# A change to a kernel

A Trainium2 kernel in raw Bass. Each change is traced through the code before it is run; then its result is given, and at the end why.

## The inputs

From the reference program:

~~~python
D_MODEL = 1024
BATCH = 1
SEQ = 256
DEPTH = 2
EPS = 1e-6
RET_HEADS = 4
RET_DK = 128
RET_DV = 128
RET_CHUNK = 128
ROPE_BASE = 10000.0
DA_PATTERNS = ((128, 1), (512, 4), (2048, 16))
DA_HEADS_PER_GROUP = 4
DA_HEADS = DA_HEADS_PER_GROUP * len(DA_PATTERNS)
DA_DH = 64
ML_HEADS = 4
ML_DK = 64
ML_DV = 128
ML_CHUNK = 128
ML_CONV = 4
D_FF = 2816
N_EXPERTS = 8
TOP_K = 2
D_FF_EXPERT = 3584
SPLIT_SIZES = (RET_HEADS * RET_DK, RET_HEADS * RET_DK, RET_HEADS * RET_DV, RET_HEADS * RET_DV,
               DA_HEADS * DA_DH, DA_HEADS * DA_DH, DA_HEADS * DA_DH,
               ML_HEADS * ML_DK, ML_HEADS * ML_DK, ML_HEADS * ML_DV, ML_HEADS * ML_DV, ML_HEADS, ML_HEADS,
               D_MODEL, D_MODEL, D_MODEL)
P_IN = sum(SPLIT_SIZES)
kernel_name = 'hybrid_gated_retention_dilattn_mlstm_moe'
_drawn_inputs = setup_inputs
def setup_inputs(seed: int = 0) -> dict:
    key = jax.random.key(seed)
    ks = jax.random.split(key, 24)
    f32 = jnp.float32
    def nrm(k, shape, scale):
        return jax.random.normal(k, shape, f32) * scale
    n_dense = (DEPTH + 1) // 2
    n_moe = DEPTH // 2
    ret_w = RET_HEADS * RET_DV
    da_out = DA_HEADS_PER_GROUP * DA_DH
    ml_w = ML_HEADS * ML_DV
    return {
        'x': nrm(ks[0], (BATCH, SEQ, D_MODEL), 1.0),
        'norm1_w': 1.0 + nrm(ks[1], (DEPTH, D_MODEL), 0.05),
        'w_in': nrm(ks[2], (DEPTH, D_MODEL, P_IN), D_MODEL ** -0.5),
        'ret_norm_w': 1.0 + nrm(ks[3], (DEPTH, ret_w), 0.05),
        'da_q_norm_w': 1.0 + nrm(ks[4], (DEPTH, DA_DH), 0.05),
        'da_k_norm_w': 1.0 + nrm(ks[5], (DEPTH, DA_DH), 0.05),
        'ml_conv_w': nrm(ks[6], (DEPTH, ML_CONV, 2 * ML_HEADS * ML_DK), ML_CONV ** -0.5),
        'ml_i_bias': nrm(ks[7], (DEPTH, ML_HEADS), 0.1),
        'ml_f_bias': jnp.linspace(3.0, 6.0, ML_HEADS, dtype=f32)[None, :] + nrm(ks[8], (DEPTH, ML_HEADS), 0.1),
        'ml_norm_w': 1.0 + nrm(ks[9], (DEPTH, ml_w), 0.05),
        'w_br_ret': nrm(ks[10], (DEPTH, ret_w, D_MODEL), ret_w ** -0.5),
        'w_br_da': nrm(ks[11], (DEPTH, da_out, D_MODEL), da_out ** -0.5),
        'w_br_ml': nrm(ks[12], (DEPTH, ml_w, D_MODEL), ml_w ** -0.5),
        'w_out': nrm(ks[13], (DEPTH, D_MODEL, D_MODEL), D_MODEL ** -0.5),
        'norm2_w': 1.0 + nrm(ks[14], (DEPTH, D_MODEL), 0.05),
        'ffn_w_gate': nrm(ks[15], (n_dense, D_MODEL, D_FF), D_MODEL ** -0.5),
        'ffn_w_up': nrm(ks[16], (n_dense, D_MODEL, D_FF), D_MODEL ** -0.5),
        'ffn_w_down': nrm(ks[17], (n_dense, D_FF, D_MODEL), D_FF ** -0.5),
        'moe_w_router': nrm(ks[18], (n_moe, D_MODEL, N_EXPERTS), D_MODEL ** -0.5),
        'moe_b_router': nrm(ks[19], (n_moe, N_EXPERTS), 0.01),
        'moe_w_gate': nrm(ks[20], (n_moe, N_EXPERTS, D_MODEL, D_FF_EXPERT), D_MODEL ** -0.5),
        'moe_w_up': nrm(ks[21], (n_moe, N_EXPERTS, D_MODEL, D_FF_EXPERT), D_MODEL ** -0.5),
        'moe_w_down': nrm(ks[22], (n_moe, N_EXPERTS, D_FF_EXPERT, D_MODEL), D_FF_EXPERT ** -0.5),
    }
def setup_inputs(seed=0):
    import zlib
    import numpy as np
    out = dict(_drawn_inputs(seed))
    spreads = {}
    factors = {'da_q_norm_w': 7.983, 'da_k_norm_w': 4.295, 'ml_i_bias': 64.0, 'moe_b_router': 3.716}
    for name, (base, spread) in spreads.items():
        noise = np.random.default_rng([zlib.crc32(name.encode()), seed]).standard_normal(out[name].shape)
        drawn = base * np.exp(spread * noise) if base else spread * noise
        out[name] = __import__('jax').numpy.asarray(drawn.astype(out[name].dtype))
    for name, factor in factors.items():
        out[name] = (out[name] * factor).astype(out[name].dtype)
    return out
~~~

## The kernel

This version passes the check below. Parts that the changes do not touch are left out, as marked.

~~~python
from contextlib import ExitStack
import math
import numpy as np
import concourse.bass as bass
from concourse import mybir
F32 = mybir.dt.float32
F32R = mybir.dt.float32r
I32 = mybir.dt.int32
ALU = mybir.AluOpType
ACT = mybir.ActivationFunctionType
AX = mybir.AxisListType.X
P = 128
D = 1024
KD = D // P
S = 256
TT = S // P
DEPTH = 2
# ... lines 18 to 20 left out
NG = len(GROUPS)
# ... lines 22 to 24 left out
TAPS = 4
FF = 2816
NE, FE = 8, 3584
C = 512
SLOT = 4 * C
KH = KD // 2
# ... lines 31 to 55 left out
E_CHUNKS = FE // C
E_SLOTS = 6 * E_CHUNKS
F_TILES = TT * (F_CHUNKS + 1)
# ... lines 59 to 69 stand in the diff
PLACES = 14
USES = E_SLOTS // PLACES
P_TAIL, P_LANES, P_TURNED, P_TOKENS = 8, 9, 12, 13
CAP = P
def _raw_places():
    table, seen, held = {}, [0] * 6, [None] * 6
    for layer in range(DEPTH):
# ... lines 77 to 87 left out
    at = 0
# ... lines 89 to 97 left out
def build(nc, a):
    with ExitStack() as ctx:
# ... lines 100 to 103 left out
        def over(place, name, shape, dt, at=0):
            return nc.alloc_sbuf_tensor_at("sb_" + name, shape, dt, offset=home[place] + at)
# ... lines 106 to 119 left out
        w1 = sb("w1", [P, TT * D])
        w2 = sb("w2", [P, GH * BLK])
        w4a = sb("w4a", [P, 4, S + TAPS - 1])
# ... lines 123 to 125 left out
        root = sb("root", [P, 128])
        eid = sb("eid", [1, 16], I32)
        idx = sb("idx", [P, 12 + ITEMS], I32)
        ps = ctx.enter_context(nc.psum_tensor("ps", [P, 8, 512], F32))
        tok_rows = nc.dram_tensor("tok_rows_dram", [S, D], F32).ap()
        ml_rows = nc.dram_tensor("ml_rows_dram", [MH, S], F32).ap()
        out_rows = nc.dram_tensor("out_rows_dram", [ITEMS * P, D], F32).ap()
# ... lines 133 to 147 stand in the diff
            return small[:, SMALL[name][0] + at:SMALL[name][0] + at + n]
        zf = z[:, :, :].rearrange("p t n -> p (t n)")
        ident, tri, ones, iota = con("ident"), con("tri"), con("ones"), con("iota")
# ... lines 151 to 154 left out
        def stat(at, n):
            return st[:, at:at + n]
# ... lines 157 to 166 left out
        dtmp = stat(244, 8)
# ... lines 168 to 172 left out
        posx = stat(324, 16).rearrange("p (t n) -> p t n", t=TT)
        slotx, slotg, slott = (stat(c, 2 * TT).rearrange("p (c t) -> p c t", c=2) for c in (356, 360, 366))
        tokf, rest = stat(364, TT), stat(370, TT)
        cnt, big, rank = stat(372, 8), stat(380, 8), stat(388, 8)
        eidf = stat(396, 16)
        selx = stat(412, 8)
# ... lines 179 to 185 left out
        w1t = w1[:, :].rearrange("p (t n) -> p t n", t=TT)
# ... lines 187 to 196 left out
        pick = spare[:, SLOT + 2 * WIDE:SLOT + 2 * WIDE + TT * CAP].rearrange("p (t n) -> p t n", t=TT)
# ... lines 198 to 205 left out
        def ranked(at, n):
            return const[:, at_rank + at:at_rank + at + n]
        places_of = ranked(0, 2 * NE)
        room, runs, key = ranked(16, NE), ranked(24, NE), ranked(32, NE)
        fewer = ranked(40, (NE - 1) * (NE - 1)).rearrange("p (a b) -> p a b", b=NE - 1)
        order_all = ranked(92, NE)
        order = order_all[:, 1:]
# ... lines 213 to 219 stand in the diff
        few_x = const[:, at_few:at_few + KD * HC].rearrange("p (k n) -> p k n", k=KD)
# ... lines 221 to 267 left out
        router_mm, logit_sb, x_quarter, gather_pair = (
            sem(n) for n in ("router_mm", "logit_sb", "x_quarter", "gather_pair"))
        lg_mm, lg_e, lg_d, sel_ok, cnt_mm, rank_ok, route_ok = (
            sem(n) for n in ("lg_mm", "lg_e", "lg_d", "sel_ok", "cnt_mm", "rank_ok", "route_ok"))
        pick_ok, gather_mm, gt_hi, gt_lo, y_ok = (
            sem(n) for n in ("pick_ok", "gather_mm", "gt_hi", "gt_lo", "y_ok"))
        table_clear, table_zero, table_out, table_rows, slots_ok, tok_stored = (
            sem(n) for n in ("table_clear", "table_zero", "table_out", "table_rows", "slots_ok", "tok_stored"))
        idx_ok, tok_in, rows_filled, rows_out, passed, spread_t, spread_sb, last_y = (
            sem(n) for n in ("idx_ok", "tok_in", "rows_filled", "rows_out", "passed", "spread_t", "spread_sb", "last_y"))
        scat_mm, slot_in, row_sum = sem("scat_mm"), sem("slot_in"), sem("row_sum")
        pool_chain, late_pick, rest_ok = sem("pool_chain"), sem("late_pick"), sem("rest_ok")
        last_ok = sem("last_ok")
# ... lines 281 to 289 stand in the diff
            return r * ROUND + at
# ... lines 291 to 303 left out
        def wait_lo(eng, layer, phase, s, r=0):
            eng.wait_ge(split, number(layer, phase, s, r) + 1)
        def wait_split(eng, layer, phase, s, r=0):
# ... lines 307 to 314 left out
        def hi_of(act, layer, phase, s, r=0):
            act.wait_ge(raw_signal(layer, phase, s), raw_count(layer, phase, s, r))
            if number(layer, phase, s) >= RING_L:
                act.wait_ge(used, number(layer, phase, s, r) + 1 - RING_L)
            k, n, raw = lane(layer, phase, s), width(layer, phase, s), raw_slot(layer, phase, s)
            if phase == "A" and s // 2 - 1 == Q_THIN:
                raw = raw[:, 0:n].rearrange("p (k n) -> p k n", k=KH)
                hi = whi[:, k, 0:n + KH * GATES].rearrange("p (k n) -> p k n", k=KH)
                nc.scalar.activation(hi[:, :, 0:n // KH], raw, ACT.Copy)
                nc.scalar.activation(hi[:, :, n // KH:], gate_weights(layer, s), ACT.Copy).then_inc(hi_done, 1)
                return
            nc.scalar.activation(whi[:, k, 0:n], raw[:, 0:n], ACT.Copy).then_inc(hi_done, 1)
        def lo_of(dve, layer, phase, s, r=0):
# ... lines 328 to 369 left out
        def e_hi_of(act, s, b, f):
            act.wait_ge(*item_landed(s, b, f))
            if first_item(b) and s < RING_L:
                act.wait_ge(used, number(1, "B", s) + 1 - RING_L)
            elif first_item(b) and s == RING_L:
                wait_lo(act, 1, "A", A_SLOTS - 1)
            else:
                wait_used(act, 1, "B", e_freed(s), b * E_CHUNKS)
            nc.scalar.activation(e_lane(s), item_place(s), ACT.Copy).then_inc(hi_done, 1)
        def e_lo_of(dve, s, b):
            hi, lo = e_lane(s), low_place(s)
            dve.wait_ge(hi_done, number(1, "B", s, b * E_CHUNKS) + 1)
            nc.vector.tensor_tensor(lo, item_place(s), hi.bitcast(F32), ALU.subtract).then_inc(split, 1)
# ... lines 383 to 390 left out
        def wait_few(eng, s, n):
            eng.wait_ge(used_few, n * E_SLOTS + (s + 1))
        def wait_used(eng, layer, phase, s, r=0):
            eng.wait_ge(used, number(layer, phase, s, r) + 1)
# ... lines 395 to 421 left out
        def _(sp):
# ... lines 423 to 438 left out
            for layer in range(DEPTH):
# ... lines 440 to 496 left out
                else:
# ... lines 498 to 502 left out
                    def load_item(j, f, after_few=False):
                        e = expert(j)
                        for s in range(E_SLOTS):
                            if after_few and s < PLACES:
                                wait_few(sp, s + (E_SLOTS - PLACES), f - 1)
                            else:
                                wait_used(sp, 1, "B", s - PLACES, (j - f) * E_CHUNKS)
                            into(s, e)
# ... lines 511 to 520 stand in the diff
                            wait_lo(sp, 1, "A", S_BR + 6)
                        elif s == P_TAIL:
                            wait_lo(sp, 1, "A", S_BR + 7)
                        elif s == P_LANES:
                            wait_used(sp, 1, "A", A_SLOTS - 1)
# ... lines 526 to 548 stand in the diff
                    sp.wait_ge(x_end, 2 * t + h + 1)
                    sp.dma_start(dst[:, t, h * C:(h + 1) * C], x[:, t, h * C:(h + 1) * C]).then_inc(out_done, 16)
            sp.wait_ge(out_done, 2 * TT * 16)
        @block.gpsimd
        def _(pool):
# ... lines 554 to 587 left out
            for layer in range(DEPTH):
                inverse_root(rstd2, ss2, D, rstd_ok)
                if layer == 0:
                    pool.wait_ge(table_clear, 1)
                    pool.dma_start(table.rearrange("(p i) o -> p (i o)", i=ITEMS), idx_all).then_inc(table_zero, 16)
                inverse_root(drs, dss, DH, root_ok)
                if layer == 0:
                    for k in range((ITEMS - NE + 1) // TT):
                        pool.dma_start(out_rows[(NE - 1) * P + k * S:(NE - 1) * P + (k + 1) * S, :],
# ... lines 597 to 602 stand in the diff
                if layer == DEPTH - 1:
# ... lines 604 to 611 left out
            def link(ins):
                links[0] += 1
                ins.then_inc(pool_chain, 1)
                pool.wait_ge(pool_chain, links[0])
            rowx, item_ = lg, rtmp
            both = stat(268, 32).rearrange("p (c t n) -> p c t n", c=2, t=TT)
# ... lines 618 to 623 stand in the diff
# ... lines 624 to 652 left out
            pool.tensor_tensor(first_of[:, 1:], first_of[:, 1:], late_of[:, 1:], ALU.add)
# ... lines 654 to 660 stand in the diff
            link(pool.tensor_tensor(third[:, 1:], third[:, 1:], rank[:, NE - 1:NE].to_broadcast([P, NE - 1]), ALU.mult))
            pool.tensor_scalar(rank, rank, float(NE - 2), None, ALU.add)
# ... lines 663 to 668 stand in the diff
            link(pool.tensor_tensor(pos, pos, per_token(room), ALU.mult))
# ... lines 670 to 675 stand in the diff
            chosen(slott, item_)
# ... lines 677 to 682 left out
# ... lines 683 to 689 stand in the diff
                                           ALU.is_equal)
# ... lines 691 to 709 left out
# ... lines 710 to 723 stand in the diff
                pool.wait_ge(sem_, value)
                pool.sem_inc(passed, 1)
# ... lines 726 to 739 stand in the diff
            for j in range(NE - 2):
                if j in FEW_IDS:
                    store_few(j)
                else:
# ... lines 744 to 750 stand in the diff
                    pool.indirect_dma_start(rows_of[c][:, t, :], None, out_rows,
# ... lines 752 to 759 left out
        def _(pe):
# ... lines 761 to 764 left out
            def mm(out, l, r, start=True, stop=True):
                return nc.tensor.matmul(out, l, r, start=start, stop=stop)
# ... lines 767 to 809 left out
            for layer in range(DEPTH):
# ... lines 811 to 1109 left out
                for h in range(2):
                    if h == 0:
# ... lines 1112 to 1118 stand in the diff
                            if k > KH:
# ... lines 1120 to 1133 left out
                mm(ps[:, 1, NE:2 * NE], ones, rt[:, 0, :], start=False).then_inc(cnt_mm, 1)
                mm(ps[:, 3, 0:NE], ones, rt[:, 0, :], stop=False)
                mm(ps[:, 3, 0:NE], ones, rt[:, 1, :], start=False).then_inc(cnt_mm, 1)
                fill(5)
# ... lines 1138 to 1151 stand in the diff
                                        hi[:, kk, cols], lo[:, kk, cols], k == 0, k == KD - 1)
# ... lines 1153 to 1168 left out
                def e_down(s, b, ch, h, wide=True, first=False, last=False):
# ... lines 1170 to 1172 left out
                    for half in range(2):
                        for kk in range(2):
                            k = 2 * h + kk
                            m = mm3(ps[:, 2 + half, :], ahi_t[:, k, :], alo_t[:, k, :],
# ... lines 1177 to 1193 stand in the diff
                            m.then_inc(gather_mm, 1)
# ... lines 1195 to 1199 left out
                def scatter():
                    pe.wait_ge(spread_sb, 1)
                    pe.wait_ge(last_y, 1)
                    for t in range(TT):
                        for c in range(2):
                            rows_c = slice(c * HC, (c + 1) * HC)
                            mm(ps[:, 4 + 2 * t + c, :], spread[rows_c, t * P:(t + 1) * P],
                               ysb[rows_c, 0:C]).then_inc(scat_mm, 1)
                def few_product(s, j, n, b, bank, wide, first=False):
# ... lines 1209 to 1215 stand in the diff
                            for c in range(2):
# ... lines 1217 to 1234 left out
                def few_down(s, n, b, ch, h, wide=True, first=False, last=False):
# ... lines 1236 to 1239 left out
                    for kk in range(2):
                        part, k = (h // 2, h % 2 * 2 + kk) if wide else (h, kk)
# ... lines 1242 to 1245 left out
                def few_item(j, n, b, more=True):
# ... lines 1247 to 1252 stand in the diff
                        few_turn(n0 + 2 * w - 2)
                        few_up(s + 4, j, n, b, n0 + 2 * w)
                        for h in range(4):
# ... lines 1256 to 1262 stand in the diff
                        few_down(36, n, b, n0 + 4, h)
# ... lines 1264 to 1268 left out
                def item(j, b):
# ... lines 1270 to 1282 left out
                    e_up(34, b, n0 + 6, wide=False)
# ... lines 1284 to 1309 stand in the diff
# ... lines 1310 to 1321 left out
            for layer in range(DEPTH):
# ... lines 1323 to 1472 left out
# ... lines 1473 to 1487 stand in the diff
# ... lines 1488 to 1521 left out
                act.wait_ge(rstd_ok, 2 * DEPTH)
                nc.scalar.activation(w1t[:, 1, :], x[:, 1, :], ACT.Copy, scale=rstd2[:, 1:2]).then_inc(tok_ok, 1)
# ... lines 1524 to 1537 stand in the diff
# ... lines 1538 to 1548 left out
                def item(j, b, f):
# ... lines 1550 to 1564 left out
# ... lines 1565 to 1580 stand in the diff
# ... lines 1581 to 1587 left out
                def few_turned_last(ch):
                    act.wait_ge(a_t, ch + (F_TILES + 1))
                    nc.scalar.activation(few_t[1][:, 0, :], ps[:, 6, 0:P], ACT.Copy).then_inc(a_hi, 1)
                def few_item(j, n):
                    n0 = j * E_CHUNKS
                    few_silu(3, n, n0)
                    few_silu(11, n, n0 + 2)
                    few_turned(n0)
                    few_silu(23, n, n0 + 4)
                    few_turned(n0 + 2)
                    few_silu(33, n, n0 + 6, wide=False)
                    few_turned(n0 + 4)
                def edge(j, b, f):
                    wait_used(act, 1, "B", 35, b * E_CHUNKS)
                    gathered_hi(j + 1)
                    for s in range(3):
                        e_hi_of(act, s, b + 1, f)
                    y_out(E_SLOTS - 1, b, j, f)
                    e_hi_of(act, 3, b + 1, f)
                def edge_to_few(j, b, f):
                    few_tokens(j + 1)
                    y_out(E_SLOTS - 1, b, j, f)
                def few_edge(j, n, b):
                    gathered_hi(j + 1)
                    few_turned_last(j * E_CHUNKS + 6)
                    for s in range(2):
                        e_hi_of(act, s, b, n + 1)
                    wait_few(act, E_SLOTS - 1, n)
                    act.wait_ge(rows_out, (j + n) * 16)
# ... lines 1617 to 1645 stand in the diff
            V = nc.vector
            chained = [0]
            def link(ins):
                chained[0] += 1
                ins.then_inc(dve_chain, 1)
                dve.wait_ge(dve_chain, chained[0])
# ... lines 1652 to 1679 left out
            for layer in range(DEPTH):
# ... lines 1681 to 1996 left out
                def route_constants():
# ... lines 1998 to 2003 left out
# ... lines 2004 to 2021 stand in the diff
# ... lines 2022 to 2105 left out
                link(V.scalar_tensor_tensor(out=posx[:, :, 0:NE], in0=ps[:, 1, 0:16].rearrange("p (t n) -> p t n", t=TT),
# ... lines 2107 to 2113 stand in the diff
                link(V.scalar_tensor_tensor(out=key, in0=cnt, scalar=float(NE), in1=iota[:, 0:NE], op0=ALU.mult,
                                            op1=ALU.add))
                others = [P, NE - 1, NE - 1]
# ... lines 2117 to 2122 stand in the diff
                    dve.wait_ge(a_t, ch + F_TILES)
                    V.tensor_tensor(in_banks(e_act, wide), in_banks(e_sil, wide), banks_of(4 if wide else 1, wide),
                                    ALU.mult).then_inc(a_ok, 2 if wide else 1)
                def e_turned(ch, wide=True):
                    each = 2 if wide else 1
                    dve.wait_ge(a_hi, ch + (F_TILES + each))
# ... lines 2129 to 2140 stand in the diff
                    dve.wait_ge(slot_in, 2 * TT * 16)
# ... lines 2142 to 2145 left out
                def item(j, b):
# ... lines 2147 to 2165 left out
# ... lines 2166 to 2173 stand in the diff
                            m.then_inc(gt_lo, 1)
# ... lines 2175 to 2185 left out
                def few_turned_last(ch):
                    dve.wait_ge(a_t, ch + (F_TILES + 1))
                    V.tensor_copy(few_t[1][:, 1, :], ps[:, 7, 0:P]).then_inc(a_lo, 1)
                def few_item(j, n, more=True):
                    n0 = j * E_CHUNKS
                    few_mult(7, n, n0)
                    few_turned(n0)
                    few_mult(15, n, n0 + 2)
                    few_turned(n0 + 2)
                    if not more:
                        add_rows(0)
                    few_mult(27, n, n0 + 4)
                    few_turned(n0 + 4)
                    if not more:
                        dve.wait_ge(row_sum, TT)
                        add_rows(1)
                    few_mult(35, n, n0 + 6, wide=False)
                    few_turned_last(n0 + 6)
                def edge_item(j, b):
# ... lines 2205 to 2231 stand in the diff
                        dve.wait_ge(scat_mm, 2 * t + c + 1)
# ... lines 2233 to 2294 left out
~~~

## The check

Each version is built for the chip and then run in the instruction-level simulator with its race detector on. The run must end, and the outputs must be finite and agree with the reference within bounds. A version can fail by a data race, a semaphore race, a deadlock, NaN or inf, wrong values, a read of memory that it has not written, or a refusal by the build. The simulator fills memory that was never written with NaN and refuses most reads of bytes that still belong to an earlier tile.

## Change 1, to the kernel above

~~~diff
--- before.py
+++ after.py
@@ -59,11 +59,12 @@
 F_SUMS = 2 * TT * F_CHUNKS
 E_SUMS = 2 * TT
 ROT_STEPS = 4
-EXTRA = TT * S // P - 1
+EXTRA = TT * S // P
 ITEMS = NE + EXTRA
 FEW = 3
+SMALL_ITEMS = FEW + 1
 ORDER_OF = (0, 3, 4, 1, 5, 6)
-FEW_IDS = (1, 4)
+FEW_IDS = (0, 1, 4)
 WIDE = 2 * C
 HC = P // 2
 E_LANES = tuple(s % 4 for s in range(4)) + tuple(s % 3 for s in range(6)) + tuple(s % 4 for s in range(E_SLOTS - 10))
@@ -133,15 +134,15 @@
         table = nc.dram_tensor("table_dram", [ITEMS * P, 1], I32).ap()
         whi4 = over("ringa0", "whi4", [P, SLOT], F32R)
         wlo4 = over("ringa1", "wlo4", [P, SLOT], F32R)
-        low_w = over("w1", "low_w", [P, SLOT], F32R, at=4 * D)
+        low_w = over("w1", "low_w", [P, SLOT], F32R, at=8 * D)
         low_masks = over("const", "low_masks", [P, SLOT], F32R, at=4 * CONST["decay"][0])
         low_z = over("z", "low_z", [P, RING_B + 1, SLOT], F32R)
         last_rows = over("whi", "last_rows", [P, 2, TT, D], F32)
         raw_wlo = over("wlo", "raw_wlo", [P, RING_L, SLOT], F32)
-        ysb = over("w4a", "ysb", [P, D], F32)
+        ysb = over("w1", "ysb", [P, D], F32, at=16 * D)
         spread = over("rows", "spread", [P, S], F32)
         raw_hlo = over("hlo", "raw_hlo", [P, SLOT], F32)
-        raw_w = over("w1", "raw_w", [P, SLOT], F32, at=4 * D)
+        raw_w = over("w1", "raw_w", [P, SLOT], F32, at=8 * D)
         def con(name):
             return const[:, CONST[name][0]:CONST[name][1]]
         def par(name, at, n=1):
@@ -213,7 +214,7 @@
         at_sel = CONST["sel"][0]
         known = const[:, at_sel:at_sel + len(ORDER_OF) * NE].rearrange("p (i n) -> p i n", n=NE)
         order_of = stat(440, len(ORDER_OF))
-        late_of, third, back = ranked(324, NE), ranked(332, NE), ranked(340, NE)
+        late_of, third, back = ranked(344, NE), ranked(352, NE), ranked(360, NE)
         sums = ranked(100, 3 * 2 * NE).rearrange("p (s n) -> p s n", n=2 * NE)
         found = ranked(148, ITEMS * 2 * NE).rearrange("p (i n) -> p i n", n=2 * NE)
         at_few = at_decay + TT * D
@@ -281,9 +282,11 @@
         used_few = sem("used_few")
         def first_item(j):
             return isinstance(j, int) and j == 0
+        def first_large(j):
+            return isinstance(j, int) and j == 2
         def gathered(j, k):
-            if first_item(j):
-                return ps[:, 4 + k // 2, k % 2 * P:(k % 2 + 1) * P]
+            if isinstance(j, int) and j < 2:
+                return ps[:, 3, k * HC:(k + 1) * HC] if j else ps[:, 4 + k // 2, k % 2 * HC:(k % 2 + 1) * HC]
             return ps[:, 4 + k // KH, k % KH * P:(k % KH + 1) * P]
         def number(layer, phase, s, r=0):
             at = layer * (A_SLOTS + F_SLOTS) + (A_SLOTS if phase == "B" else 0) + s
@@ -511,10 +514,12 @@
                     def load_few(j, n, b):
                         e = expert(j)
                         for s in range(E_SLOTS):
-                            if s < PLACES:
+                            if s >= PLACES:
+                                wait_few(sp, s - PLACES, n)
+                            elif isinstance(n, int) and n == 1:
+                                wait_few(sp, s + (E_SLOTS - PLACES), 0)
+                            else:
                                 wait_used(sp, 1, "B", s - PLACES, b * E_CHUNKS)
-                            else:
-                                wait_few(sp, s - PLACES, n)
                             into(s, e)
                     for s in range(1, E_SLOTS):
                         if s == 6:
@@ -526,23 +531,22 @@
                         elif s == P_TURNED:
                             sp.wait_ge(router_mm, 1)
                         elif s == P_TOKENS:
-                            sp.wait_ge(gather_mm, 2)
-                            sp.wait_ge(tok_stored, 16)
+                            sp.wait_ge(lg_mm, 1)
                         elif s >= PLACES:
-                            wait_used(sp, 1, "B", s - PLACES)
+                            wait_few(sp, s - PLACES, 0)
                         into(s, 0)
                     sp.wait_ge(route_ok, 1)
-                    load_few(1, 0, 1)
-                    load_item(2, 1, after_few=True)
-                    load_item(3, 1)
-                    load_few(4, 1, 3)
-                    load_item(5, 2, after_few=True)
+                    load_few(1, 1, 0)
+                    load_item(2, 2, after_few=True)
+                    load_item(3, 2)
+                    load_few(4, 2, 2)
+                    load_item(5, 3, after_few=True)
                     sp.wait_ge(last_ok, 1)
                     last = sp.value_load(eid[0:1, 14:15], min_val=NE - 1, max_val=ITEMS - 1)
                     with sp.Fori(NE - 2, last) as j:
-                        load_item(j, 2)
-                    before_last = sp.value_load(eid[0:1, 13:14], min_val=NE - FEW, max_val=ITEMS - FEW)
-                    load_few(last, 2, before_last)
+                        load_item(j, 3)
+                    before_last = sp.value_load(eid[0:1, 13:14], min_val=NE - SMALL_ITEMS, max_val=ITEMS - SMALL_ITEMS)
+                    load_few(last, 3, before_last)
             dst = a["out"].rearrange("b (t p) d -> p (b t) d", p=P)
             for t in range(TT):
                 for h in range(2):
@@ -597,6 +601,9 @@
                                        a["x"].rearrange("b s d -> (b s) d")).then_inc(rows_filled, 16)
                     pool.dma_start(out_rows[P:(NE - 1) * P, :].rearrange("(n u p) d -> u n p d", u=6, p=HC)[1],
                                    a["x"].rearrange("b (n p) d -> (b n) p d", p=HC)[0:FEW - 1]).then_inc(rows_filled, 16)
+                    for r0, n in ((HC, HC), ((ITEMS - 1) * P, P)):
+                        pool.dma_start(out_rows[r0:r0 + n, :],
+                                       a["x"].rearrange("b s d -> (b s) d")[0:n, :]).then_inc(rows_filled, 16)
                 inverse_root(rrs, rss, RDV, root_ok)
                 spread_rows(layer)
                 inverse_root(mrs, mss, MDV, root_ok)
@@ -618,6 +625,7 @@
             pos = root[:, 0:16].rearrange("p (t n) -> p t n", t=TT)
             part = root[:, 16:48].rearrange("p (c t n) -> p c t n", c=2, t=TT)
             late, early = root[:, 48:50], root[:, 50:52]
+            beyond, twice = root[:, 60:62].unsqueeze(2), root[:, 62:63]
             term = root[:, 52:60].rearrange("p (a c t) -> p a c t", a=2, c=2)
             per_token = lambda v: v.unsqueeze(1).to_broadcast([P, TT, NE])
             per_choice = lambda v: v.unsqueeze(1).to_broadcast([P, 2, TT, NE])
@@ -654,7 +662,9 @@
             link(pool.tensor_tensor(runs[:, 1:], runs[:, 1:], back[:, 1:], ALU.mult))
             link(pool.tensor_tensor(first_of[:, 1:], first_of[:, 1:], runs[:, 1:], ALU.subtract))
             link(pool.tensor_tensor(big, cnt, room, ALU.subtract))
+            link(pool.tensor_scalar(twice, big[:, 0:1], CAP + 0.5, None, ALU.is_gt))
             link(pool.tensor_scalar(big, big, 0.5, None, ALU.is_gt))
+            link(pool.tensor_tensor(big[:, 0:1], big[:, 0:1], twice, ALU.add))
             link(pool.tensor_tensor(sums[:, 1, NE:], big, sums[:, 0, NE - 1:2 * NE - 1], ALU.add))
             link(pool.tensor_tensor(sums[:, 2, NE:], sums[:, 1, NE:], sums[:, 1, NE - 2:2 * NE - 2], ALU.add))
             link(pool.tensor_tensor(rank, sums[:, 2, NE:], sums[:, 2, NE - 4:2 * NE - 4], ALU.add))
@@ -663,6 +673,7 @@
             link(pool.tensor_tensor(first_of[:, 1:], first_of[:, 1:], third[:, 1:], ALU.add))
             pool.tensor_tensor(pos, posx, per_token(room), ALU.subtract)
             link(pool.tensor_tensor(selx, rank, first_of, ALU.subtract))
+            link(pool.tensor_tensor(selx[:, 0:1], selx[:, 0:1], twice, ALU.subtract))
             link(pool.tensor_scalar(pos, pos, -0.5, None, ALU.is_gt))
             link(pool.tensor_tensor(item_, pos, per_token(selx), ALU.mult))
             link(pool.tensor_tensor(item_, item_, per_token(first_of), ALU.add))
@@ -670,6 +681,8 @@
             link(pool.tensor_tensor(pos, posx, pos, ALU.subtract))
             link(pool.tensor_scalar(rowx, item_, float(CAP), None, ALU.mult))
             link(pool.tensor_tensor(rowx, rowx, pos, ALU.add))
+            link(pool.tensor_scalar(beyond, pos[:, :, 0:1], CAP - 0.5, 1.0 - CAP * ITEMS, ALU.is_gt, ALU.mult))
+            link(pool.tensor_tensor(item_[:, :, 0:1], item_[:, :, 0:1], beyond, ALU.add))
             link(pool.tensor_scalar(pos, pos, float(ITEMS), None, ALU.mult))
             link(pool.tensor_tensor(item_, pos, item_, ALU.add))
             chosen(slotg, rowx)
@@ -683,7 +696,7 @@
             pool.tensor_copy(idx[:, 6:6 + 2 * TT], slott.rearrange("p c t -> p (c t)")).then_inc(slots_ok, 1)
             link(pool.tensor_scalar(rest[:, 0:1], rank[:, NE - 1:NE], float(CAP), float(CAP), ALU.mult, ALU.add))
             link(pool.tensor_tensor(tokf, slotx[:, 1, :], rest[:, 0:1].to_broadcast([P, TT]), ALU.subtract))
-            pool.wait_ge(gather_mm, 2)
+            pool.wait_ge(gather_mm, 4)
             for t in range(TT):
                 for half in range(2):
                     m = pool.tensor_scalar(pick[:, t, half * HC:(half + 1) * HC], iota[:, 0:HC], tokf[:, t:t + 1], None,
@@ -710,14 +723,14 @@
             for n in (8, 4, 2):
                 link(pool.tensor_tensor(found[:, :, 0:n], found[:, :, 0:n], found[:, :, n:2 * n], ALU.add))
             pool.tensor_scalar(eidf[:, 14:15], rank[:, NE - 1:NE], 1.0, None, ALU.add)
-            pool.tensor_scalar(eidf[:, 13:14], rank[:, NE - 1:NE], float(FEW - 2), None, ALU.subtract)
+            pool.tensor_scalar(eidf[:, 13:14], rank[:, NE - 1:NE], float(SMALL_ITEMS - 2), None, ALU.subtract)
             link(pool.tensor_tensor(eidf[:, 0:ITEMS].unsqueeze(2), found[:, :, 0:1], found[:, :, 1:2], ALU.add))
             pool.tensor_copy(eid[:, 1 + n_known:], eidf[0:1, 1 + n_known:]).then_inc(last_ok, 1)
             pool.wait_ge(table_out, 2 * TT * 16)
             pool.dma_start(idx_all, table.rearrange("(p i) o -> p (i o)", i=ITEMS)).then_inc(table_rows, 16)
             pool.wait_ge(table_rows, 16)
             pool.wait_ge(tok_stored, 16)
-            pool.wait_ge(rows_filled, (ITEMS - NE + 1) // TT * 16 + 16)
+            pool.wait_ge(rows_filled, (ITEMS - NE + 1) // TT * 16 + 3 * 16)
             pool.wait_ge(last_ok, 1)
             last = pool.value_load(eid[0:1, 14:15], min_val=NE - 1, max_val=ITEMS - 1)
             def wait_then(sem_, value):
@@ -726,14 +739,16 @@
             def fetch_next(j):
                 wait_then(gather_mm, j * 2 + 2)
                 pool.tensor_copy(idx_now, idx[:, bass.ds(j + 13, 1)]).then_inc(idx_ok, 1)
-                wait_then(idx_ok, j + 1)
+                wait_then(idx_ok, j)
                 pool.indirect_dma_start(tok, None, tok_rows, at_rows(idx_now)).then_inc(tok_in, 16)
-                wait_then(y_ok, j + 1)
             def store(j):
                 fetch_next(j)
+                wait_then(y_ok, j + 1)
                 pool.dma_start(out_rows[bass.ds(j * P, P), :], ysb[:, :]).then_inc(rows_out, 16)
             def store_few(j):
-                fetch_next(j)
+                if j > 0:
+                    fetch_next(j)
+                wait_then(y_ok, j + 1)
                 for c in range(2):
                     pool.dma_start(out_rows[bass.ds(j * P, HC), c * C:(c + 1) * C],
                                    ysb[c * HC:(c + 1) * HC, 0:C]).then_inc(rows_out, 16)
@@ -744,7 +759,7 @@
                     store(j)
             with pool.Fori(NE - 2, last) as j:
                 store(j)
-            wait_then(rows_out, last * 16 + (FEW - 1) * 16)
+            wait_then(rows_out, last * 16 + (SMALL_ITEMS - 1) * 16)
             wait_then(gather_mm, last * 2 + 2)
             for c in range(2):
                 for t in range(TT):
@@ -1112,7 +1127,6 @@
                         pe.wait_ge(ht_lo, 4 * (3 * layer + 2) + 2)
                     else:
                         turn_rest()
-                        wait_lo(pe, 1, "B", 0)
                         fill(14)
                     for k in range(KH * h, KH * h + KH):
                         if h == 1 and k % 2 == 0:
@@ -1138,14 +1152,12 @@
                 def e_product(s, b, bank, wide, item=None):
                     kn = 2 if wide else KH
                     for q in range(KD // kn):
-                        if item is not None and not first_item(item) and q * kn % KH == 0:
-                            pe.wait_ge(gt_lo, item * 2 + (2 + q * kn // KH + 1))
+                        if item is not None and q * kn % KH == 0:
+                            pe.wait_ge(gt_lo, item * 2 + (q * kn // KH + 1))
                         wait_lo(pe, 1, "B", s + q, b * E_CHUNKS)
                         hi, lo = (w.rearrange("p (k n) -> p k n", k=kn) for w in (e_lane(s + q), low_place(s + q)))
                         for kk in range(kn):
                             k = q * kn + kk
-                            if first_item(item) and k % 2 == 0:
-                                pe.wait_ge(gt_lo, k // 2 + 1)
                             for c in range(2 if wide else 1):
                                 cols = slice(c * C, (c + 1) * C)
                                 m = mm3(ps[:, bank + c, :], tok_hi[:, k, :], tok_lo[:, k, :],
@@ -1177,17 +1189,18 @@
                                     hi[:, kk, half * C:(half + 1) * C], lo[:, kk, half * C:(half + 1) * C],
                                     first and k == 0, last and k == 3)
                     m.then_inc(used, 1)
-                def gather():
-                    pe.wait_ge(pick_ok, 1)
+                def gather(j):
+                    pe.wait_ge(pick_ok, j + 1)
                     for k in range(KD):
                         for t in range(TT):
-                            m = mm(gathered(0, k), w1t[:, t, k * P:(k + 1) * P], pick[:, t, :], start=t == 0, stop=t == 1)
+                            m = mm(gathered(j, k), w1t[:, t, k * P:(k + 1) * P], pick[:, t, j * HC:(j + 1) * HC],
+                                   start=t == 0, stop=t == 1)
                         if k == KD - 1:
                             m.then_inc(gather_mm, 2)
-                        elif k % 2 == 1:
+                        elif j == 0 and k % 2 == 1:
                             m.then_inc(gather_pair, 1)
                 def turn_gathered(n):
-                    pe.wait_ge(tok_in, n * 16)
+                    pe.wait_ge(tok_in, (n - 1) * 16)
                     for k in range(KD):
                         m = turn(gathered(n, k), tok[:, k * P:(k + 1) * P])
                         if k % KH == KH - 1:
@@ -1209,7 +1222,7 @@
                     kn, cols = (2, C) if wide else (KH, C // 2)
                     for q in range(KD // kn):
                         if first and q * kn % KH == 0:
-                            pe.wait_ge((gt_hi, gt_lo)[q * kn // KH], j * 2 + 4)
+                            pe.wait_ge((gt_hi, gt_lo)[q * kn // KH], j * 2 + 2)
                         pe.wait_ge(*item_landed(s + q, b, n))
                         w = item_place(s + q).rearrange("p (k n) -> p k n", k=kn)
                         for kk in range(kn):
@@ -1247,6 +1260,8 @@
                     n0 = j * E_CHUNKS
                     few_gate(0, j, n, b, n0, first=True)
                     few_up(4, j, n, b, n0)
+                    if first_item(j):
+                        gather(1)
                     for w in range(1, 3):
                         s = (0, 8, 20)[w]
                         few_gate(s, j, n, b, n0 + 2 * w)
@@ -1256,7 +1271,7 @@
                             few_down(s + 8, n, b, n0 + 2 * w - 2, h, first=w == 1)
                     few_gate(32, j, n, b, n0 + 6, wide=False)
                     few_turn(n0 + 4)
-                    if more:
+                    if more and not first_item(j):
                         turn_gathered(j + 1)
                     few_up(34, j, n, b, n0 + 6, wide=False)
                     for h in range(2):
@@ -1284,26 +1299,26 @@
                     for h in range(2):
                         e_down(36, b, n0 + 4, h)
                     e_turn(n0 + 6, wide=False)
-                    if first_item(j):
+                    if first_large(j):
                         turn_picks()
                     for h in range(2, 4):
                         e_down(36, b, n0 + 4, h)
                     for h in range(2):
                         e_down(40, b, n0 + 6, h, wide=False, last=True)
                 pe.wait_ge(tok_ok, TT)
-                gather()
-                item(0, 0)
-                few_item(1, 0, 1)
-                item(2, 1)
-                item(3, 2)
-                few_item(4, 1, 3)
-                item(5, 3)
+                gather(0)
+                few_item(0, 0, 0)
+                few_item(1, 1, 0)
+                item(2, 0)
+                item(3, 1)
+                few_item(4, 2, 2)
+                item(5, 2)
                 pe.wait_ge(last_ok, 1)
                 last = pe.value_load(eid[0:1, 14:15], min_val=NE - 1, max_val=ITEMS - 1)
                 with pe.Fori(NE - 2, last) as j:
-                    item(j, j - 2)
-                before_last = pe.value_load(eid[0:1, 13:14], min_val=NE - FEW, max_val=ITEMS - FEW)
-                few_item(last, 2, before_last, more=False)
+                    item(j, j - 3)
+                before_last = pe.value_load(eid[0:1, 13:14], min_val=NE - SMALL_ITEMS, max_val=ITEMS - SMALL_ITEMS)
+                few_item(last, 3, before_last, more=False)
                 scatter()
         @block.scalar
         def _(act):
@@ -1473,15 +1488,13 @@
                 for half in range(2):
                     turned_hi(3 * layer + 1, yt_turned, 4 * layer, None, (2 * half, 2 * half + 1))
                     hi_of(act, layer, "A", S_BR + 7 + half)
-                first_hi = (lambda s: hi_of(act, 0, "B", s)) if layer == 0 else (lambda s: e_hi_of(act, s, 0, 0))
-                first_hi(0)
+                if layer == 0:
+                    hi_of(act, 0, "B", 0)
                 turned_hi(3 * layer + 2, ht_turned, 8 * layer + 4, norm2, (0, 1))
-                first_hi(1)
                 if layer == 0:
-                    first_hi(2)
+                    hi_of(act, 0, "B", 1)
+                    hi_of(act, 0, "B", 2)
                 turned_hi(3 * layer + 2, ht_turned, 8 * layer + 4, norm2, (2, 3))
-                if layer > 0:
-                    first_hi(2)
                 if layer == 0:
                     def f_silu(s, i, r=0, n=C):
                         wait_used(act, 0, "B", s, r)
@@ -1524,14 +1537,11 @@
                 act.wait_ge(lg_d, 1)
                 nc.scalar.activation(v12[:, :, 2:3], v12[:, :, 2:3], ACT.Exp).then_inc(lg_e, 1)
                 def gathered_hi(n):
-                    part = 2 if first_item(n) else KH
                     for k in range(KD):
-                        if first_item(n) and k % part == 0 and k < KD - part:
-                            act.wait_ge(gather_pair, k // part + 1)
-                        elif k % part == 0:
-                            act.wait_ge(gather_mm, 2 if first_item(n) else n * 2 + k // part + 1)
+                        if k % KH == 0:
+                            act.wait_ge(gather_mm, n * 2 + k // KH + 1)
                         m = nc.scalar.activation(tok_hi[:, k, :], gathered(n, k), ACT.Copy, scale=par("norm2", KD + k))
-                        if k % part == part - 1:
+                        if k % KH == KH - 1:
                             m.then_inc(gt_hi, 1)
                 def e_silu(s, b, ch, wide=True):
                     wait_used(act, 1, "B", s, b * E_CHUNKS)
@@ -1565,16 +1575,25 @@
                     highs(37, 40)
                     e_turned(n0 + 6, wide=False)
                     highs(41, 41)
-                    if first_item(j):
+                    if first_large(j):
                         act.wait_ge(spread_t, 1)
                         nc.scalar.activation(spread[:, :], ps[:, 7, 0:S], ACT.Copy).then_inc(spread_sb, 1)
                 def few_tokens(j):
-                    act.wait_ge(gather_mm, j * 2 + 1)
+                    if not first_item(j):
+                        act.wait_ge(gather_mm, j * 2 + 1)
                     for k in range(KH):
+                        if first_item(j) and k % 2 == 0:
+                            act.wait_ge(gather_pair, k // 2 + 1)
                         m = nc.scalar.activation(few_x[:, k, :], gathered(j, k)[:, 0:HC], ACT.Copy,
                                                  scale=par("norm2", KD + k))
                         if k % 2 == 1:
                             m.then_inc(gt_hi, 1)
+                def few_to_few(j, n):
+                    wait_few(act, 35, n)
+                    few_tokens(j + 1)
+                    few_turned_last(j * E_CHUNKS + 6)
+                    wait_few(act, E_SLOTS - 1, n)
+                    nc.scalar.activation(ysb[:, 0:C], ps[:, 2, :], ACT.Copy).then_inc(y_ok, 1)
                 def few_silu(s, n, ch, wide=True):
                     cols = C if wide else C // 2
                     wait_few(act, s, n)
@@ -1617,29 +1636,29 @@
                     nc.scalar.activation(ysb[:, 0:C], ps[:, 2, :], ACT.Copy).then_inc(y_ok, 1)
                     for s in range(2, 4):
                         e_hi_of(act, s, b, n + 1)
-                gathered_hi(0)
-                e_hi_of(act, 3, 0, 0)
-                item(0, 0, 0)
-                edge_to_few(0, 0, 0)
-                few_item(1, 0)
-                few_edge(1, 0, 1)
-                item(2, 1, 1)
-                edge(2, 1, 1)
-                item(3, 2, 1)
-                edge_to_few(3, 2, 1)
-                few_item(4, 1)
-                few_edge(4, 1, 3)
-                item(5, 3, 2)
+                few_tokens(0)
+                few_item(0, 0)
+                few_to_few(0, 0)
+                few_item(1, 1)
+                few_edge(1, 1, 0)
+                item(2, 0, 2)
+                edge(2, 0, 2)
+                item(3, 1, 2)
+                edge_to_few(3, 1, 2)
+                few_item(4, 2)
+                few_edge(4, 2, 2)
+                item(5, 2, 3)
                 act.wait_ge(last_ok, 1)
                 last = act.value_load(eid[0:1, 14:15], min_val=NE - 1, max_val=ITEMS - 1)
                 with act.Fori(NE - 2, last) as j:
-                    edge(j - 1, j - 3, 2)
-                    item(j, j - 2, 2)
-                edge_to_few(last - 1, last - 3, 2)
-                few_item(last, 2)
+                    edge(j - 1, j - 4, 3)
+                    item(j, j - 3, 3)
+                before_last = act.value_load(eid[0:1, 13:14], min_val=NE - SMALL_ITEMS, max_val=ITEMS - SMALL_ITEMS)
+                edge_to_few(last - 1, before_last - 1, 3)
+                few_item(last, 3)
                 few_turned_last(last * E_CHUNKS + 6)
-                wait_few(act, E_SLOTS - 1, FEW - 1)
-                act.wait_ge(rows_out, last * 16 + (FEW - 1) * 16)
+                wait_few(act, E_SLOTS - 1, SMALL_ITEMS - 1)
+                act.wait_ge(rows_out, last * 16 + (SMALL_ITEMS - 1) * 16)
                 nc.scalar.activation(ysb[:, 0:C], ps[:, 2, :], ACT.Copy).then_inc(last_y, 1)
         @block.vector
         def _(dve):
@@ -2004,18 +2023,19 @@
                     V.memset(sums[:, :, :], 0.0)
                     V.memset(places_of[:, 0:1], 0.0)
                     V.memset(order_all[:, 0:1], -1.0)
-                    V.memset(room[:, 0:1], float(CAP))
+                    V.memset(room[:, 0:1], float(HC))
                 x_add(0)
-                first_lo = (lambda s: lo_of(dve, 0, "B", s)) if layer == 0 else (lambda s: e_lo_of(dve, s, 0))
-                first_lo(0)
-                if layer == DEPTH - 1:
+                if layer == 0:
+                    lo_of(dve, 0, "B", 0)
+                else:
                     route_constants()
                 turned_lo(3 * layer + 2, norm2, (0, 1))
-                first_lo(1)
+                if layer == 0:
+                    lo_of(dve, 0, "B", 1)
                 x_add(1)
                 total()
                 if layer == 0:
-                    first_lo(2)
+                    lo_of(dve, 0, "B", 2)
                 turned_lo(3 * layer + 2, norm2, (2, 3))
                 if layer == 0:
                     def lo_(s, r=0):
@@ -2107,7 +2127,7 @@
                                             scalar=1000.0, in1=rt, op0=ALU.add, op1=ALU.mult))
                 link(V.tensor_scalar(posx[:, :, 0:NE], posx[:, :, 0:NE], 1000.0, None, ALU.subtract))
                 for t in range(TT):
-                    m = V.tensor_scalar(pick[:, t, :], iota, posx[:, t, 0:1], None, ALU.is_equal)
+                    m = V.tensor_scalar(pick[:, t, 0:HC], iota[:, 0:HC], posx[:, t, 0:1], None, ALU.is_equal)
                 m.then_inc(pick_ok, 1)
                 dve.wait_ge(cnt_mm, 2)
                 link(V.tensor_copy(cnt, ps[:, 3, 0:NE]))
@@ -2117,6 +2137,14 @@
                 link(V.tensor_tensor(fewer, key[:, 1:].unsqueeze(1).to_broadcast(others),
                                      key[:, 1:].unsqueeze(2).to_broadcast(others), ALU.is_lt))
                 V.tensor_reduce(order, fewer, AX, ALU.add).then_inc(rank_ok, 1)
+                dve.wait_ge(rank_ok, 1)
+                fewest, at_fewest, pos_fewest = dtmp, stat(196, 16).rearrange("p (t n) -> p t n", t=TT), stat(220, TT)
+                link(V.tensor_scalar(fewest, order_all, 0.0, None, ALU.is_equal))
+                link(V.tensor_tensor(at_fewest, posx[:, :, 0:NE], fewest.unsqueeze(1).to_broadcast([P, TT, NE]), ALU.mult))
+                link(V.tensor_reduce(pos_fewest, at_fewest, AX, ALU.add))
+                for t in range(TT):
+                    m = V.tensor_scalar(pick[:, t, HC:], iota[:, 0:HC], pos_fewest[:, t:t + 1], None, ALU.is_equal)
+                m.then_inc(pick_ok, 1)
                 def e_mult(s, b, ch, wide=True):
                     wait_used(dve, 1, "B", s, b * E_CHUNKS)
                     dve.wait_ge(silu, ch + (F_TILES + (2 if wide else 1)))
@@ -2129,12 +2157,11 @@
                     minus_hi(turned_blocks(alo_t, wide), banks_of(6, wide), None,
                              turned_blocks(ahi_t, wide)).then_inc(a_lo, each)
                 def e_lo_tokens(j):
-                    part = 2 if first_item(j) else KH
                     for k in range(KD):
-                        if k % part == 0:
-                            dve.wait_ge(gt_hi, k // part + 1 if first_item(j) else j * 2 + (2 + k // part + 1))
+                        if k % KH == 0:
+                            dve.wait_ge(gt_hi, j * 2 + (k // KH + 1))
                         m = minus_hi(tok_lo[:, k, :], gathered(j, k), par("norm2", KD + k), tok_hi[:, k, :])
-                        if k % part == part - 1:
+                        if k % KH == KH - 1:
                             m.then_inc(gt_lo, 1)
                 def add_rows(c):
                     dve.wait_ge(rest_ok, 1)
@@ -2166,8 +2193,13 @@
                     e_turned(n0 + 6, wide=False)
                     lows(41, 41)
                 def few_tokens(j):
-                    dve.wait_ge(gather_mm, j * 2 + 2)
+                    if not first_item(j):
+                        dve.wait_ge(gather_mm, j * 2 + 2)
                     for k in range(KH, KD):
+                        if first_item(j) and k == KH:
+                            dve.wait_ge(gather_pair, 3)
+                        elif first_item(j) and k == KH + 2:
+                            dve.wait_ge(gather_mm, 2)
                         m = V.tensor_scalar(few_x[:, k, :], gathered(j, k)[:, 0:HC], par("norm2", KD + k), None,
                                             ALU.mult)
                         if k % 2 == 1:
@@ -2205,27 +2237,26 @@
                     e_lo_tokens(j)
                     for s in range(4):
                         e_lo_of(dve, s, b)
-                e_lo_tokens(0)
-                for s in range(2, 4):
-                    e_lo_of(dve, s, 0)
-                item(0, 0)
+                few_tokens(0)
+                few_item(0, 0)
+                wait_few(dve, 35, 0)
                 few_tokens(1)
-                few_item(1, 0)
-                edge_item(2, 1)
-                item(2, 1)
-                edge_item(3, 2)
-                item(3, 2)
+                few_item(1, 1)
+                edge_item(2, 0)
+                item(2, 0)
+                edge_item(3, 1)
+                item(3, 1)
                 few_tokens(4)
-                few_item(4, 1)
-                edge_item(5, 3)
-                item(5, 3)
+                few_item(4, 2)
+                edge_item(5, 2)
+                item(5, 2)
                 dve.wait_ge(last_ok, 1)
                 last = dve.value_load(eid[0:1, 14:15], min_val=NE - 1, max_val=ITEMS - 1)
                 with dve.Fori(NE - 2, last) as j:
-                    edge_item(j, j - 2)
-                    item(j, j - 2)
+                    edge_item(j, j - 3)
+                    item(j, j - 3)
                 few_tokens(last)
-                few_item(last, 2, more=False)
+                few_item(last, 3, more=False)
                 dve.wait_ge(row_sum, 2 * TT)
                 for t in range(TT):
                     for c in range(2):
~~~

### Trace

1. Hunks in order.
- Constants: EXTRA 3→4, ITEMS 11→12, SMALL_ITEMS=4, FEW_IDS gains 0.
- Overlays: `low_w`/`raw_w` move from w1+4D to w1+8D bytes; `ysb` from w4a to w1+16D.
- `late_of, third, back` move to 344..367.
- `gathered` gets 64-wide slices: item 0 in banks 4–7, item 1 in bank 3.
- SP: wait sources for slots; item numbering.
- Pool: two extra fills of out_rows; `beyond`, `twice`; waits on gather_mm 4; `fetch_next`/`store_few` counts.
- PE: `wait_lo` before fill dropped; `gather(j)`; gt/tok_in counts; item order.
- ACT: layer-1 first hi removed; `few_tokens(0)`, `few_to_few`.
- DVE: room[0]=64; second pick; `few_tokens(0)`.

2. Overlay bytes. `w1` is [P, 2048] F32, 8192 bytes, which is 8D. `low_w` is SLOT·4 = 8192 bytes, so it now spans 8D..16D, and `ysb` 16D..20D: disjoint from each other and wholly past w1. `gather(1)` reads `w1t[:, t, ...]` late, so the old tail overlap would have been wrong; it is gone. The P_TOKENS load therefore no longer needs `tok_stored`, and it waits on lg_mm. What lies at 8D..20D is w2, then w4a and a buffer from left-out lines 123–125; these look like mixer scratch, but their last readers are not printed.

3. `found` is ranked 148 + 12·16 = 340, so the old 324 would be overwritten; 344 clears it. `eidf` has 16 columns: 0..11 items, 13, 14. No clash. `idx` is sized 12+ITEMS.

4. Does routing stay right with room 64 for expert 0? `big[:,0:1]` is cnt−64; `twice` is set above 128.5, so counts from 193 to 256 give two extra items. `sums` then adds 2. `selx` subtracts twice, giving the first extra. For pos ≥ 128, row = item·128+pos falls in item+1, which is right, and the table index pos·12+item + 1 − 1536 = (pos−128)·12+item+1, also right. `beyond` and `twice` use root 60..62; `term` ends at 60. Each producer is linked. How `found` names the first of two extras rests on left-out lines; by the shown sum, an unmatched item gives expert 0, which is the wanted id.

5. out_rows filling: the loop covers rows 896..1407 in (12−8+1)//2 = 2 DMAs; the added DMA covers 1408..1535, and another covers rows 64..127. Increments: 2 + 1 + 2 = 5, and the wait is 2·16+3·16 = 80. Equal.

6. Second pick. `order_all` holds −1 for expert 0, so `is_equal 0.0` picks exactly one other expert. `dve.wait_ge(rank_ok, 1)` orders the reduce first; the chain links the rest. The masked positions sum to that expert's posx. Scratch at stat 196, 220 and 244 may have other names; a Pool user at that moment is not shown. `pick[:, t, HC:]` is written before `pick_ok` 2, read by `gather(1)`, and overwritten by Pool only after `gather_mm` 4. It must now survive few items until `turn_picks` in item 2; the views of `few_t` are left out.

7. Token counts. `few_tokens(0)`: ACT increments gt_hi at k=1,3, DVE increments gt_lo at k=5,7, so 2 each; `few_gate` waits j·2+2 = 2. Item 1 waits 4. Item 2's `e_product` waits gt_lo 5 then 6, and its DVE waits gt_hi 5 then 6. All are met by four prior increments plus its own. gather_pair gives 3 (k=1,3,5), the waits reach 3, and gather_mm 2 covers the last pair. gather_mm after item 1 is 4; `turn_gathered(2)` raises it to 6.

8. Pool fetches: `store_few(0)` skips the fetch. `store_few(1)` waits gather_mm 4, copies idx column 14 for item 2, idx_ok 1 = j, tok_in 16; PE waits (2−1)·16. At j=2 it waits gather_mm 6, idx_ok 2. In the loop the pattern persists. y_ok is j+1 in both stores.

9. rows_out: item 0 gives 32. `few_edge(1,1,0)` waits (1+1)·16 = 32. `few_edge(4,2,2)` waits 96: 32+32+16+16 = 96. Last: items before it contribute last+3 units, the wait is last·16+48. Equal.

10. Slot loads: 42 slots, 14 places. Item 1, s=0 waits `wait_few(28, 0)`; s=14 waits `wait_few(0, 1)`. Item 2, s=0 waits few 28 of n=1; s=14 waits used of b=0. Item 4 with b=2 waits for the two large items. `before_last` is rank−2 = last−3; at last=7 it is 4 (items 2,3,5,6). The loop's `item(j, j-3)` gives 3 at j=6. ACT's `edge(5, 2, 3)` agrees.

11. Removed first hi/lo of item 0: the four hi and lo lanes for b=0 now come from `few_edge(1,1,0)` (two, then two) and `edge_item(2,0)` (four). Counts agree with `number(1,"B",s)`. The dropped `wait_lo(pe,1,"B",0)` must go, since that split now depends on PE reaching item 1; keeping it would have hung.

12. Deadlock in the new gather: `gather(1)` follows `few_up(4)` and waits pick_ok 2, which DVE issues before `few_tokens(0)`, already required by `few_gate`. Closes.

13. Bank 3. The count sums live there; DVE copies `cnt` before pick_ok 2, so PE's write is ordered. Printed few drains use bank 2, turns use 6 and 7. `few_tokens(1)` runs after `wait_few(…,35,0)` on both engines, so few_x is free.

14. Are the readers of bank 3 ordered? ACT reads k 0–3 and DVE k 4–7 of the same bank with no wait between them. The Trainium skill's PSUM page counts reads against reads from ScalarE and VectorE as a chip collision. DVE also passes `few_turned_last` first, which waits for PE's turn after the last mult, while ACT starts right after used_few 35; the overlap is likely small but not forbidden. No bytes are written, so a detector of conflicting accesses may have nothing to report. It stays open.

15. Bank 2 between items 0 and 1: `few_to_few` copies it after the last slot of item 0, then y_ok 1. PE's first few_down wait is in left-out lines.

16. Weighing: every printed count agrees. The riskiest new access is the shared read of bank 3, ordered against writes by gather_mm 4; next are the unseen owners of 8D..20D and of pick's neighbours. The forecast is that the version should pass, with an unordered access as the main alternative.

Verdict before the run: it passes the check (chance of passing: 64 in 100).

### Result

The version failed with a data race.

~~~text
PsumBankConflict: PSUM bank conflict (core 0): DVE READ(ps) and the earlier Activation READ(ps) both use PSUM bank 3, partitions 0-31, and nothing orders them: the earlier instruction is Activation instruction #404 and engine DVE is only synchronized with Activation instructions through #400.
Prior Instruction I-11066 : ACT Activation out=[dt.float32@sb_const_set+2624:[[4352, 128], [1, 64]]] in=[dt.float32@ps_set+1728:[[4096, 128], [1, 64]], 0, dt.float32@sb_small_set+27:[[288, 128], [1, 1]], 0] func=ActivationFunctionType.Copy  update:S[gt_hi]++1
Current Instruction I-13102 : DVE TensorScalarPtr wait:S[gather_mm]>=4 out=[dt.float32@sb_const_set+2688:[[4352, 128], [1, 64]]] in=[dt.float32@ps_set+1792:[[4096, 128], [1, 64]], dt.float32@sb_small_set+28:[[288, 128], [1, 1]]] op0=AluOpType.mult reverse0=False op1=AluOpType.bypass reverse1=False apply_transpose=False is_tensor_scalar_addr=False is_scalar_tensor_tensor=False is_tensor_tensor_scan=False negate_second_output=False 
~~~

## Trying a fix

Step 14 found this: ps+1728 is item 1's k = 3 and ps+1792 its k = 4, both in bank 3. ACT instruction #404 is unordered before DVE's read, which waits only for `gather_mm` 4. DVE also needs `gt_hi` 4, ACT's last increment there.

~~~diff
--- before.py
+++ after.py
@@ -2196,4 +2196,6 @@
                     if not first_item(j):
                         dve.wait_ge(gather_mm, j * 2 + 2)
+                    if isinstance(j, int) and j == 1:
+                        dve.wait_ge(gt_hi, j * 2 + 2)
                     for k in range(KH, KD):
                         if first_item(j) and k == KH:
~~~

`few_tokens` on ACT adds two to `gt_hi` for each of items 0 and 1, so 4 comes with the k = 3 read. ACT needs only `used_few` and `gather_mm` there and nothing DVE does later, so no cycle forms. Items 0 and 4 onwards split the engines by bank. The remaining risk is a later fault that the first one hid, in scratch overlays or left-out lines; passing is somewhat more likely than not. Chance of passing: 66 in 100.

The patched version passed the check.

The run confirms that ordering DVE's bank 3 reads after Activation's `gt_hi` 4 removes the conflict; the patched version was not run on a chip. It cures the fault, giving up the overlap of the two halves of `few_tokens(1)`. The read itself carries only the wait for `gather_mm` 4, as the message prints it; `wait_few(dve, 35, 0)` stands before it, and that wait is for PE too. "items 0 and 4 onwards split the engines by bank" fails for item 5 and the loop's items, where `gt_hi` orders both engines' reads.

## Why change 1 failed

The deciding rule is the check's own, and the Trainium skill's PSUM page says the same: two engines in one bank and quadrant must be ordered, reads against reads and disjoint columns included.

Before the change item 1 used `4 + k // KH`, which gave Activation bank 4 and DVE bank 5, so the two halves needed no order between them.

A run on a chip is at risk when the reads overlap in time: that page reports `PSUM_COLLISION` for a ScalarE read against a VectorE read, and says that colliding reads mostly get wrong data.

The trace in hindsight. Step 14 had the pair, the bank and the skill's rule, then doubted that the check would report the pair: "No bytes are written, so a detector of conflicting accesses may have nothing to report." The step left the matter open, but that guess was wrong: the check reports a pair of reads.

The small overlap it expected was no defence either, since the failing version had no wait between the two. `few_to_few` runs `few_tokens(j + 1)` right after `wait_few(act, 35, n)`, and DVE's next waits were for PE.

Step 16 then weighed the riskiest access by "ordered against writes by gather_mm 4", which answers a different pair, and forecast a pass. Placing item 0 (pairs over banks 4 to 7: Activation 4 and 5, DVE 6 and 7) beside item 1 (all in bank 3) would have shown the loss.

The counts of steps 5, 7, 9 and 10 recount correctly. Step 15's open question about bank 2 was not settled by the first message; the patched version keeps those lines and passed.

To carry over. When a change moves a PSUM tile that two engines access in parts, work out the bank of each engine's part. Two unordered accesses by different engines to one bank and quadrant, reads against reads included, are a fault even at disjoint columns.
